# A change to a kernel

A Trainium2 kernel in raw Bass for eight cores. Each change is traced through the code before it is run; then its result is given, and at the end why.

## The inputs

From the reference program:

~~~python
D_MODEL = 1024
BATCH = 16
SEQ = 2048
DEPTH = 1
DEC_BATCH = 8
DEC_SEQ = 32
PAST_LEN = 1024
CHUNK = 64
PLE_DIM = 256
EPS = 1e-6
NEG_INF = -1e30
N_HEADS_A = 16
HEAD_DIM_A = 64
ATT_WIDTH = N_HEADS_A * HEAD_DIM_A
LEFT_CHUNKS = 8
ATT_PAST = LEFT_CHUNKS * CHUNK
BAND = ATT_PAST + CHUNK
REL_CLIP = 128
SSM_EXPAND = 2
D_INNER = SSM_EXPAND * D_MODEL
SSM_HEAD_DIM = 64
N_HEADS_S = D_INNER // SSM_HEAD_DIM
N_GROUPS = 4
HEADS_PER_GROUP = N_HEADS_S // N_GROUPS
D_STATE = 128
SSM_CONV = 4
CONV_DIM = D_INNER + 2 * N_GROUPS * D_STATE
D_FF = 3 * D_MODEL
FFN_CONV = 3
IN_SIZES = (ATT_WIDTH, ATT_WIDTH, ATT_WIDTH, D_INNER, CONV_DIM, N_HEADS_S, 2 * D_MODEL)
N_IN = 3 * ATT_WIDTH + D_INNER + CONV_DIM + N_HEADS_S + 2 * D_MODEL
def setup_inputs(seed: int = 0) -> dict:
    key = jax.random.key(seed)
    ks = jax.random.split(key, 40)
    f32 = jnp.float32
    def nrm(k, shape, s):
        return s * jax.random.normal(k, shape, f32)
    l_att = min(ATT_PAST, PAST_LEN)
    dt0 = jnp.exp(jax.random.uniform(ks[20], (DEPTH, N_HEADS_S), f32, math.log(1e-3), math.log(1e-1)))
    dt_bias = dt0 + jnp.log(-jnp.expm1(-dt0))
    a_log = jnp.log(jax.random.uniform(ks[21], (DEPTH, N_HEADS_S), f32, 1.0, 16.0))
    return {
        'x_prompt': nrm(ks[0], (BATCH, SEQ, D_MODEL), 1.0),
        'x_sample': nrm(ks[1], (DEC_BATCH, DEC_SEQ, D_MODEL), 1.0),
        'cache_k': nrm(ks[2], (DEPTH, DEC_BATCH, l_att, N_HEADS_A, HEAD_DIM_A), 1.0),
        'cache_v': nrm(ks[3], (DEPTH, DEC_BATCH, l_att, N_HEADS_A, HEAD_DIM_A), 1.0),
        'state_ssm': nrm(ks[4], (DEPTH, DEC_BATCH, N_HEADS_S, SSM_HEAD_DIM, D_STATE), 0.1),
        'state_conv_ssm': nrm(ks[5], (DEPTH, DEC_BATCH, SSM_CONV - 1, CONV_DIM), 1.0),
        'state_conv_ffn': nrm(ks[6], (DEPTH, DEC_BATCH, FFN_CONV - 1, 2 * D_FF), 1.0),
        'p_prompt': nrm(ks[7], (DEPTH, BATCH, SEQ, PLE_DIM), 1.0),
        'p_sample': nrm(ks[8], (DEPTH, DEC_BATCH, DEC_SEQ, PLE_DIM), 1.0),
        'g_mix': 1.0 + nrm(ks[9], (DEPTH, D_MODEL), 0.05),
        'w_in': nrm(ks[10], (DEPTH, D_MODEL, N_IN), D_MODEL ** -0.5),
        'b_gate': nrm(ks[11], (DEPTH, 2 * D_MODEL), 0.01),
        'g_q': 1.0 + nrm(ks[12], (DEPTH, HEAD_DIM_A), 0.05),
        'g_k': 1.0 + nrm(ks[13], (DEPTH, HEAD_DIM_A), 0.05),
        'rel_bias': nrm(ks[14], (DEPTH, N_HEADS_A, 2 * REL_CLIP + 1), 0.1),
        'conv_ssm_w': nrm(ks[15], (DEPTH, SSM_CONV, CONV_DIM), SSM_CONV ** -0.5),
        'conv_ssm_b': nrm(ks[16], (DEPTH, CONV_DIM), 0.01),
        'dt_bias': dt_bias,
        'a_log': a_log,
        'd_skip': 1.0 + nrm(ks[17], (DEPTH, N_HEADS_S), 0.1),
        'g_ssm': 1.0 + nrm(ks[18], (DEPTH, D_INNER), 0.05),
        'w_proj_a': nrm(ks[19], (DEPTH, ATT_WIDTH, D_MODEL), ATT_WIDTH ** -0.5),
        'w_proj_b': nrm(ks[22], (DEPTH, D_INNER, D_MODEL), D_INNER ** -0.5),
        'w_out': nrm(ks[23], (DEPTH, D_MODEL, D_MODEL), D_MODEL ** -0.5),
        'g_ffn': 1.0 + nrm(ks[24], (DEPTH, D_MODEL), 0.05),
        'w_up': nrm(ks[25], (DEPTH, D_MODEL, 2 * D_FF), D_MODEL ** -0.5),
        'ffn_conv_w': nrm(ks[26], (DEPTH, FFN_CONV, 2 * D_FF), FFN_CONV ** -0.5),
        'ffn_conv_b': nrm(ks[27], (DEPTH, 2 * D_FF), 0.01),
        'w_down': nrm(ks[28], (DEPTH, D_FF, D_MODEL), D_FF ** -0.5),
        'g_ple': 1.0 + nrm(ks[29], (DEPTH, D_MODEL), 0.05),
        'w_ple_gate': nrm(ks[30], (DEPTH, D_MODEL, D_MODEL), D_MODEL ** -0.5),
        'w_ple': nrm(ks[31], (DEPTH, PLE_DIM, D_MODEL), PLE_DIM ** -0.5),
    }
~~~

## The kernel

This version passes the check below. Parts that the changes do not touch are left out, as marked.

~~~python
import numpy as np
from contextlib import ExitStack
import concourse.bass as bass
import concourse.mybir as mybir
from concourse.bass_utils import run_bass_kernel_spmd
F32 = mybir.dt.float32
BF16 = mybir.dt.bfloat16
AF = mybir.ActivationFunctionType
ALU = mybir.AluOpType
AX = mybir.AxisListType
EPS = 1e-6
D = 1024
# ... lines 13 to 16 left out
for _name, _w in [('gmix', 8), ('gffn', 8), ('gple', 8), ('gq', 1), ('gk', 1), ('bgate', 16), ('cw', 96), ('cb', 24),
                  ('fw', 144), ('fb', 48), ('dtb', 32), ('alog', 32), ('dskip', 16), ('gssm', 16), ('ch', 16)]:
# ... lines 19 to 24 left out
    def at(self, t, u=0, back=0):
        return self.handle, self.step * max(0, t * self.per + u + 1 - back)
    def inc(self, t, u=0):
        assert self.count == t * self.per + u, (self.handle, self.count, t, u)
        self.count += 1
        return self.handle, self.step
class Tile:
    def __init__(self, t, kind, s, ti, NT):
        self.t, self.s, self.ti = t, s, ti
        self.sample = kind == 's'
        self.bs = 32 if self.sample else 128
        self.nb = 1 if self.sample else 4
        self.ncol = self.bs * self.nb
        self.first = self.sample or ti == 0
        self.last = self.sample or ti == NT - 1
        self.t0 = 0 if self.sample else ti * 512
# ... lines 41 to 45 left out
        else:
            groups = []
            for kbs in ([(-1,), (0,), (-4, 1), (-3, 2), (-2, 3)] if ti else [(0,), (1, 3), (2,)]):
                c, g = 0, []
                for kb in kbs:
                    q0, q1 = max(kb, 0), min(kb + 4, 3)
                    g.append((self.cur if kb >= 0 else 1 - self.cur, kb % 4, 128, q0, q1 - q0 + 1, c, kb - q0 + 4))
                    c += 128 * (q1 - q0 + 1)
                groups.append(g)
        for g in groups:
            near, far = [], []
            for (_, _, nk, q0, n, c, k) in g:
# ... lines 58 to 61 left out
                elif k == 3:
# ... lines 63 to 67 left out
def build(SEQ, NSEQ=2, SAMPLE=True):
# ... lines 69 to 110 left out
    W_V, W_Q, W_DT, W_X, W_Z = 0, 2, 6, (7, 8, 10, 11, 13, 15), (9, 12, 14, 16)
# ... lines 112 to 116 left out
    W_PB = len(plan)
# ... lines 118 to 129 left out
        for (wap, r0, nk, c0, ncol) in plan[j]:
# ... lines 131 to 141 left out
    for i, T in enumerate([T for T in tiles if T.last]):
        T.e = i
    NTILES = len(tiles)
    n = 0
    for T in tiles:
        T.ub = n
        n += 8 * T.nu
    stg_base, n = [], 0
    for T in tiles:
        if T.last:
            stg_base.append(n)
            n += 8 + 2 * T.nb
    with ExitStack() as st:
        def sb(name, shape, dt):
            return st.enter_context(nc.sbuf_tensor(name, list(shape), dt))
        def sig(name, per, step=1):
            return Sig(st.enter_context(nc.semaphore(name)), per, step)
        xt = sb("xt", [128, 4, D], F32)
        hTw = sb("hTw", [128, 8, 516], BF16)
        hT = hTw[:, :, 4:516]
# ... lines 162 to 174 left out
        uhalo = sb("uhalo", [128, 48, 2], F32)
        cst = sb("cst_sb", [128, NCST], F32)
        mk = sb("mk_sb", [128, 6, 128], BF16)
        identf = sb("identf", [128, 128], F32)
# ... lines 179 to 184 left out
        PS = st.enter_context(nc.psum_tensor("PS", [128, 4096], F32))
        def bank(i):
            return PS[:, i * 512:(i + 1) * 512]
        def bankb(i):
            return PS[:, i * 512:(i + 1) * 512].bitcast(BF16)
        def C(name, i=0, n=1):
            return cst[:, _off[name] + i:_off[name] + i + n]
# ... lines 192 to 195 left out
        aneg = C('alog', 0, 32)
# ... lines 197 to 202 left out
        def sc2(i):
            return PS[:, i * 1024:(i + 1) * 1024].rearrange("p (h c) -> p h c", h=2)
# ... lines 205 to 211 left out
        t1 = R1[:, :, :].rearrange("p c t -> p (c t)").bitcast(F32)[:, 0:4096].rearrange("p (c t) -> p c t", c=8)
# ... lines 213 to 230 left out
        def x_tm(T, b):
            return kTb[1 - T.cur][:, :, :].rearrange("p c t -> p (c t)")[:, (b % 2) * 2048:(b % 2 + 1) * 2048]
        def yg(T, b):
            return vb[1 - T.cur][:, :, :].rearrange("p b c -> p (b c)")[:, (b % 2) * 2048:(b % 2 + 1) * 2048]
        def dg(T):
            return vb[1 - T.cur][:, :, :].rearrange("p b c -> p (b c)")[:, 4096:4224]
        exo_all = sm[:, 0:384].rearrange("p (b c) -> p b c", c=96)
        a_hi_all = sm[:, 384:448].bitcast(BF16)
        a_lo_all = sm[:, 448:512].bitcast(BF16)
        ssy = ssb[:, 8:16]
        tmpB = [scr_f(i * 2048, 512) for i in range(2)]
        cac = [[scr_f(o, 512) for o in (4096 + k * 4096, 6144 + k * 4096, k * 2048)] for k in range(2)]
        gl = [scr_f(12288 + i * 2048, 512) for i in range(2)]
        pet = scr_b(16384, 1024).rearrange("p (c t) -> p c t", c=2)
        def cv2(i):
# ... lines 246 to 251 stand in the diff
        l_cst, l_mk, l_id, l_bx = (sig(n, 1, 16) for n in ("l_cst", "l_mk", "l_id", "l_bx"))
        l_hst, l_ck = (sig(n, 1, 16) for n in ("l_hst", "l_ck"))
        l_cv = sig("l_cv", 4, 16)
        l_w = [sig("l_w%d" % i, 1, 16) for i in range(NSLOT)]
        o_w = [sig("o_w%d" % i, 1, 16) for i in range(NSLOT)]
        l_x = [sig("l_x%d" % i, 1, 16) for i in range(4)]
        l_xr = [sig("l_xr%d" % i, 1, 16) for i in range(4)]
        o_y = [sig("o_y%d" % i, 1, 16) for i in range(4)]
        l_pe = sig("l_pe", 1, 16)
# ... lines 261 to 267 stand in the diff
        d_past = sig("d_past", 4)
        p_qk, a_qsq, p_qn, a_qln, a_qrs, d_qk = (sig(n, 16) for n in ("p_qk", "a_qsq", "p_qn", "a_qln", "a_qrs", "d_qk"))
        d_knf, p_kt, a_kst = (sig(n, 8) for n in ("d_knf", "p_kt", "a_kst"))
        p_v, a_v, d_vst = (sig(n, 8) for n in ("p_v", "a_v", "d_vst"))
        p_z, a_z = sig("p_z", 16), sig("a_z", 16)
        p_x, a_xc, d_xt, a_xs = sig("p_x", 24), sig("a_xc", 24), sig("d_xt", 72), sig("a_xs", 24)
        p_dt, d_dt = sig("p_dt", 1), sig("d_dt", 1)
        p_sc, a_ex, d_pt, p_pv = (sig(n, 1) for n in ("p_sc", "a_ex", "d_pt", "p_pv"))
        a_dln, a_drc, d_ya = (sig(n, 8) for n in ("a_dln", "a_drc", "d_ya"))
        a_dt, d_ac, p_cum, a_cum, d_spl, d_w2 = sig("a_dt", 3), sig("d_ac", 4), sig("p_cum", 2), sig("a_cum", 1), sig("d_spl", 10), sig("d_w2", 1)
        l_seg, l_sc = sig("l_seg", 16, 16), sig("l_sc", 8, 16)
        o_seg = sig("o_seg", 1, 16)
        p_cb, a_cb, p_xm, a_xm = sig("p_cb", 4), sig("a_cb", 4), sig("p_xm", 12), sig("a_xm", 12)
        p_seg, a_dec, d_xw, d_m, p_y, p_yo, p_st = (sig(n, 16) for n in ("p_seg", "a_dec", "d_xw", "d_m", "p_y", "p_yo", "p_st"))
        d_tm, d_yv, g_yg, g_hd, d_hs, a_hb = (sig(n, 16) for n in ("d_tm", "d_yv", "g_yg", "g_hd", "d_hs", "a_hb"))
# ... lines 283 to 289 stand in the diff
        def w_loads(i):
            return sum(len(plan[k]) if k < NPLAN else 1 for k in range(i % NSLOT, i + 1, NSLOT))
        def last_use(t, j):
            T = tiles[t]
            if j < W_Q:
                return p_v.at(t, (j + 1) * T.nb - 1)
            if j < W_DT:
                return p_qk.at(t, 4 * (j - W_Q) + 3)
            if j == W_DT:
                return p_dt.at(t)
            if j in W_X:
                return p_x.at(t, 4 * W_X.index(j) + 3)
            if j in W_Z:
                return p_z.at(t, (W_Z.index(j) + 1) * T.nb - 1)
            if j < W_PA:
                return p_g.at(t, 4 * (j - W_G) + 3)
# ... lines 306 to 311 left out
            if j < W_D:
                return p_u.at(t, 4 * (j - W_U) + 3)
# ... lines 314 to 317 left out
        def pe_program(pe):
            def mm_fm(out, slot, c, src, ncol, nk=8, koff=0, start=True, stop=True):
                ins = None
                for kc in range(nk):
                    ins = pe.matmul(out, lhsT=slot[:, kc, c * 128:(c + 1) * 128], rhs=src[:, koff + kc, 0:ncol],
                                    start=(start and kc == 0), stop=(stop and kc == nk - 1))
                return ins
            def mm_tm(out, slot, src, b, bs, nk=8, ncols=512, koff=0, start=True, stop=True):
                ins = None
                for kc in range(nk):
                    ins = pe.matmul(out, lhsT=src[:, koff + kc, b * 128: b * 128 + bs], rhs=slot[:, kc, 0:ncols],
                                    start=(start and kc == 0), stop=(stop and kc == nk - 1))
# ... lines 330 to 334 left out
            def rms_T(T, w, b):
# ... lines 336 to 339 left out
                for kc in range(8):
                    ins = pe.transpose(out=bankb(6 + b % 2)[:, kc * 128: kc * 128 + T.bs], in_=xnb[b % 2][0:T.bs, kc * 128:(kc + 1) * 128],
                                       identity=identb[0:T.bs, 0:T.bs])
                ins.then_inc(*p_xT.inc(T.t, u))
            def qk_norm(T, c):
# ... lines 345 to 348 left out
                if c >= 8 and T.last:
# ... lines 350 to 352 left out
                    for b in range(T.nb):
                        ins = pe.transpose(out=bank(4)[0:T.bs, b * 128:(b + 1) * 128], in_=knf[:, T.cols(b)], identity=identf[:, :])
                    ins.then_inc(*p_kt.inc(T.e, c - 8))
            def v_proj(T):
                nb = T.nb
                if T.t > 0 and tiles[T.t - 1].last:
                    pe.wait_ge(*a_end.at(tiles[T.t - 1].e, 5))
                for u in range(2 * nb):
                    blk, b = divmod(u, nb)
                    if b == 0:
                        slot = weights(T, W_V + blk)
                    if blk == 0:
                        pe.wait_ge(*d_hT.at(T.t, b))
                    if u >= 2:
                        pe.wait_ge(*a_v.at(T.t, u - 2))
                        if T.last:
                            pe.wait_ge(*d_vst.at(T.e, u - 2))
                    elif u == 1 and nb == 1:
                        pe.wait_ge(*a_v.at(T.t, 0))
                    mm_tm(bank(4 + u % 2)[0:T.bs, :], slot, hT, b, T.bs).then_inc(*p_v.inc(T.t, u))
            def qk(T):
                t, ncol = T.t, T.ncol
                for c in range(16):
                    if c % 4 == 0:
                        slot = weights(T, W_Q + c // 4)
                    if c == 0 and t > 0:
                        pe.wait_ge(*d_p.at(t - 1, 15))
                    elif c == 2:
                        pe.wait_ge(*a_v.at(t, 2 * T.nb - 1))
                        if T.last:
                            pe.wait_ge(*d_vst.at(T.e, 2 * T.nb - 1))
                    elif c >= 4:
                        pe.wait_ge(*d_qk.at(t, c - 4))
                    mm_fm(bank((0, 1, 5, 6)[c % 4])[:, 0:ncol], slot, c % 4, hT, ncol).then_inc(*p_qk.inc(t, c))
# ... lines 387 to 389 left out
            def z_unit(T, u):
                blk, b = divmod(u, T.nb)
                slot = weights(T, W_Z[blk])
                if u >= 2:
                    pe.wait_ge(*a_z.at(T.t, u - 2))
                mm_tm(bank(6 + u % 2)[0:T.bs, :], slot, hT, b, T.bs).then_inc(*p_z.inc(T.t, u))
            def dt_proj(T):
                slot, ins = weights(T, W_DT), None
                for b in range(T.nb):
                    ins = mm_tm(bank(3)[0:T.bs, 32 * b:32 * b + 32], slot, hT, b, T.bs, ncols=32)
                ins.then_inc(*p_dt.inc(T.t))
            def conv_half(T, pair, slot, c, width, half):
                t0, ins = 5 - width + 256 * half, None
                for kc in range(8):
                    ins = pe.matmul(cv2(pair)[:, half, 0:255 + width], lhsT=slot[:, kc, c * 128:(c + 1) * 128],
                                    rhs=hTw[:, kc, t0:t0 + 255 + width], start=(kc == 0), stop=(kc == 7))
                return ins
            def conv_sample(T, pair, slot, c, width, q0, row):
                pe.transpose(out=cv2(pair)[:, 0, 0:width - 1], in_=row, identity=identf[q0:q0 + width - 1, q0:q0 + width - 1])
                ins = None
                for kc in range(8):
                    ins = pe.matmul(cv2(pair)[:, 0, width - 1:width + 31], lhsT=slot[:, kc, c * 128:(c + 1) * 128], rhs=hTw[:, kc, 4:36],
                                    start=(kc == 0), stop=(kc == 7))
                return ins
            def x_proj(T):
# ... lines 415 to 417 left out
                if T.last:
# ... lines 419 to 421 left out
                for c in range(24):
                    slot = weights(T, W_X[c // 4])
                    if c >= 3:
                        pe.wait_ge(*d_xt.at(t, 3 * (c - 3) + 2))
                    if T.sample:
                        q0 = 32 * (c // 8)
                        conv_sample(T, c % 3, slot, c % 4, 4, q0, xt[q0:q0 + 3, 1, (c % 8) * 128:(c % 8 + 1) * 128]).then_inc(*p_x.inc(t, c))
                    else:
                        conv_half(T, c % 3, slot, c % 4, 4, 0)
                        conv_half(T, c % 3, slot, c % 4, 4, 1).then_inc(*p_x.inc(t, c))
                    for u in z_after(T, c):
                        z_unit(T, u)
            def scores(T, j):
# ... lines 435 to 440 left out
                for (sl, bk, nk, q0, n, c, k) in T.units[j % T.nu][0]:
                    for half in range(2):
                        p0 = half * 64
                        ins = pe.matmul(sc2(j % 2)[0:nk, half, c: c + n * nq], lhsT=kTb[sl][p0:p0 + 64, hp, bk * 128: bk * 128 + nk],
                                        rhs=qT[p0:p0 + 64, hp, q0 * 128: q0 * 128 + n * nq], start=True, stop=True, skip_group_check=True)
                ins.then_inc(*p_sc.inc(T.ub + j))
            def values(T, j):
# ... lines 448 to 451 left out
                elif first and hp == 1:
                    pe.wait_ge(*a_cum.at(T.t, 1 if T.sample else 0))
                    pe.wait_ge(*d_spl.at(T.t, 9))
                elif first and T.last and hp == 0:
                    pe.wait_ge(*a_kst.at(T.e, 7))
                ins = None
                for i, (sl, bk, nk, q0, n, c, k) in enumerate(T.units[j % T.nu][0]):
                    cols, w, start = slice(q0 * 128, q0 * 128 + n * nq), n * nq, first and i == 0
# ... lines 460 to 483 left out
            def ssd_sums(T):
# ... lines 485 to 496 left out
                pe.transpose(out=bank(7)[0:n, 128:128 + nt], in_=lnd[0:nt, 0:n], identity=identf[0:nt, 0:nt]).then_inc(*p_cum.inc(t, 1))
            def ssd_cb(T, b):
# ... lines 499 to 501 left out
                elif b > 0:
# ... lines 503 to 509 left out
            def ssd_x(T, b, k):
# ... lines 511 to 516 left out
                for i, c in enumerate(((16, 17, 18, 19, 0, 1, 2, 3), range(4, 12), range(12, 16))[k]):
                    ins = pe.transpose(out=bankb(4)[0:nt, i * 128:(i + 1) * 128], in_=R1[:, c, cb], identity=identb)
# ... lines 519 to 555 left out
            def ssd_yT(T, b, k):
                t, nt, nb = T.t, T.bs, T.nb
                bk = 4 + k if b == nb - 1 else 4
                if k == 0:
# ... lines 560 to 562 left out
                    elif b + 2 < nb:
# ... lines 564 to 566 left out
                elif b < nb - 1:
# ... lines 568 to 573 left out
            def gate(T, c):
                if c >= 2:
                    pe.wait_ge(*a_gt.at(T.t, c - 2))
                mm_fm(bank(2 + c % 2)[:, 0:T.ncol], weights(T, W_G + c // 4), c % 4, hT, T.ncol).then_inc(*p_g.inc(T.t, c))
            def proj_a(T, c):
# ... lines 579 to 581 left out
                elif c >= 2:
# ... lines 583 to 612 left out
            def merge(T):
                t, ncol, bs, nb = T.t, T.ncol, T.bs, T.nb
                pe.wait_ge(*d_yb.at(t, 4 * nb - 1))
                for c in range(8):
                    if c % 2 == 0:
                        slot = weights(T, W_PB + c // 2).rearrange("p k (h n) -> p (k h) n", h=2)
                    if c < 2:
                        pe.wait_ge(*d_pa.at(t, 6 + c))
                    else:
                        pe.wait_ge(*d_pb.at(t, 2 * (c - 2)))
                    ins = None
                    for kc in range(16):
                        ins = pe.matmul(bank(c % 2)[:, 0:ncol], lhsT=slot[:, kc, (c % 2) * 128:(c % 2 + 1) * 128], rhs=ybT[:, 0:nb, kc, 0:bs], start=(kc == 0), stop=(kc == 15))
                    ins.then_inc(*p_pb.inc(t, c))
                pe.wait_ge(*d_pb.at(t, 15))
                slots = [weights(T, W_O + half) for half in range(2)]
                for u in range(2 * nb):
                    b, half = divmod(u, 2)
                    if u >= 2:
                        pe.wait_ge(*d_o.at(t, u - 2))
                    mm_tm(bank(u % 2)[0:bs, :], slots[half], mT, b, bs).then_inc(*p_o.inc(t, u))
                    if half == 0 and b >= 2:
# ... lines 635 to 640 stand in the diff
                if T.sample:
                    pe.wait_ge(*l_uh.at(0, 2))
                    pe.wait_ge(*d_hT.at(t, 2 * nb - 1))
                else:
                    pe.wait_ge(*d_hT.at(t, nb + 1))
                for c in range(24):
# ... lines 647 to 654 stand in the diff
                        if u >= 4:
# ... lines 656 to 666 stand in the diff
                        pe.wait_ge(*g_gu.at(t, 8 * kg + 7))
                        for b in range(nb):
                            if half == 1 and kg == 0:
                                pe.wait_ge(*d_d.at(t, b))
                            elif kg == 0 and b % 2 == 0:
                                pe.wait_ge(*d_ut.at(t, 2 * (44 + b // 2) + 1))
                            ins = mm_tm(bank(b)[0:bs, :], slot, R1, b, bs, koff=8 * kg, start=(kg == 0), stop=(kg == 2))
                            if kg == 2:
                                ins.then_inc(*p_d.inc(t, half * nb + b))
                            elif b == nb - 1:
                                ins.then_inc(*p_dk.inc(t, 2 * half + kg))
            def ple(T, N):
                t, bs, nb = T.t, T.bs, T.nb
                rms_T(T, 2, 0)
                pe.wait_ge(*l_pe.at(t))
                for u in range(2 * nb):
                    half, b = divmod(u, nb)
                    if b == 0:
                        slotg = weights(T, W_P + 2 * half)
                    if u == 0:
                        slotp = weights(T, W_P + 1)[:, 0:4, :].rearrange("p (k h) n -> p h k n", h=2)
                    if half == 0:
                        if b + 1 < nb:
                            rms_T(T, 2, b + 1)
                        pe.wait_ge(*d_hT.at(t, 2 * nb + b))
# ... lines 692 to 694 left out
                    elif u == 1 and nb == 1:
                        pe.wait_ge(*d_p.at(t, 0))
                    mm_tm(bank(bg)[0:bs, :], slotg, hT, b, bs)
                    mm_tm(bank(bg + 1)[0:bs, :], slotp[:, half], pet, b, bs, nk=2).then_inc(*p_p.inc(t, u))
                    if half == 1 and N is not None and b < N.nb:
                        rms_T(N, 0, b)
            def states_out(T):
                e = T.e
                pe.wait_ge(*d_p.at(T.t, 4 * T.nb - 1))
                for q in range(4):
                    ins = None
                    for k in range(4):
                        c = 4 * q + k
                        ins = pe.transpose(out=bank(q)[:, k * 128:(k + 1) * 128], in_=hst[:, c * 128:(c + 1) * 128], identity=identf[:, :])
                    ins.then_inc(*p_end.inc(e, q))
                pe.transpose(out=bank(4)[0:72, 0:128], in_=xhalo[:, :, :].rearrange("p c r -> p (c r)"), identity=identf[:, :]).then_inc(*p_end.inc(e, 4))
                pe.transpose(out=bank(5)[0:96, 0:128], in_=uhalo[:, :, :].rearrange("p c r -> p (c r)"), identity=identf[:, :]).then_inc(*p_end.inc(e, 5))
# ... lines 712 to 715 left out
            for T in tiles:
# ... lines 717 to 725 left out
                if T.last:
                    states_out(T)
        def act_program(act):
            def rms_A(T, w, b):
                t, u, bs = T.t, T.nb * (w - 1) + b, T.bs
                sc = ssb[:, 4 * (b % 2):4 * (b % 2) + 4]
                if w == 1:
                    act.wait_ge(*d_o.at(t, 2 * b + 1))
# ... lines 734 to 737 left out
                act.activation(out=junk[0:bs, :], in_=xt[0:bs, b, :], func=AF.Square, accum_out=sc[0:bs, 0:1]).then_inc(*a_sq.inc(t, u))
                act.wait_ge(*a_sq.at(t, u))
                act.activation(out=sc[0:bs, 1:2], in_=sc[0:bs, 0:1], func=AF.Ln, scale=1.0 / D, bias=EPS).then_inc(*a_rln.inc(t, u))
                act.wait_ge(*a_rln.at(t, u))
                act.activation(out=sc[0:bs, 2:3], in_=sc[0:bs, 1:2], func=AF.Exp, scale=-0.5).then_inc(*a_rms.inc(t, u))
# ... lines 743 to 747 left out
            def rms_rs(T):
                bs, nb = T.bs, T.nb
                act.wait_ge(*a_sq0.at(T.t, nb - 1))
                act.activation(out=ssb[0:bs, 20:20 + nb], in_=ssb[0:bs, 16:16 + nb], func=AF.Ln, scale=1.0 / D, bias=EPS).then_inc(*a_ln0.inc(T.t))
                act.wait_ge(*a_ln0.at(T.t))
                act.activation(out=ssb[0:bs, 24:24 + nb], in_=ssb[0:bs, 20:20 + nb], func=AF.Exp, scale=-0.5).then_inc(*a_rms0.inc(T.t))
# ... lines 754 to 757 left out
            def qk_B(T, c):
# ... lines 759 to 761 left out
                act.activation(out=rs[i][:, 0:ncol], in_=bank(2 + 5 * i)[:, 0:ncol], func=AF.Ln, scale=1.0 / 64, bias=EPS).then_inc(*a_qln.inc(t, c))
                act.wait_ge(*a_qln.at(t, c))
                act.activation(out=rs[i][:, 0:ncol], in_=rs[i][:, 0:ncol], func=AF.Exp, scale=-0.5).then_inc(*a_qrs.inc(t, c))
                if c >= 8 and T.last:
# ... lines 766 to 769 left out
                    act.activation(out=stg[0:T.bs, n % 2, 0:T.nb * 128], in_=bank(4)[0:T.bs, 0:T.nb * 128], func=AF.Copy).then_inc(*a_kst.inc(T.e, c - 8))
            def v_evac(T):
                for u in range(2 * T.nb):
                    blk, b = divmod(u, T.nb)
                    act.wait_ge(*p_v.at(T.t, u))
                    act.activation(out=vbh[T.cur][0:T.bs, b, 8 * blk:8 * blk + 8, 0:64], in_=bank(4 + u % 2)[0:T.bs, :].rearrange("p (h d) -> p h d", d=64), func=AF.Copy).then_inc(*a_v.inc(T.t, u))
# ... lines 776 to 782 left out
            def x_conv(T):
                t = T.t
                for c in range(24):
                    act.wait_ge(*p_x.at(t, c))
                    act.wait_ge(*a_xs.at(t, c, back=3))
                    act.activation(out=cv_out(T, cacc[c % 3]), in_=cv_in(T, c % 3, 0), func=AF.Identity, scale=C('cw', c * 4), bias=C('cb', c)).then_inc(*a_xc.inc(t, c))
# ... lines 789 to 793 left out
            def dt_in(T):
# ... lines 795 to 799 left out
                act.activation(out=dtv, in_=lnx[0:nt, 0:n], func=AF.Ln, bias=1.0).then_inc(*a_dt.inc(t, 1))
# ... lines 801 to 808 left out
            def att_den(T, m):
# ... lines 810 to 814 left out
                act.activation(out=rden[m % 2][:, 0:T.ncol], in_=rden[m % 2][:, 0:T.ncol], func=AF.Exp, scale=-1.0).then_inc(*a_drc.inc(T.t, m))
            def attention(T):
                dt_in(T)
                for j in range(8 * T.nu):
# ... lines 819 to 823 left out
                    if T.sample:
                        act.activation(out=pT[j % 3][:, :, 0:128], in_=sc2(j % 2)[:, :, 0:128], func=AF.Exp, scale=0.125)
                        act.activation(out=pT[j % 3][0:32, :, 128:160], in_=sc2(j % 2)[0:32, :, 128:160], func=AF.Exp, scale=0.125).then_inc(*a_ex.inc(u))
                    else:
                        act.activation(out=pT[j % 3][:, :, 0:w], in_=sc2(j % 2)[:, :, 0:w], func=AF.Exp, scale=0.125).then_inc(*a_ex.inc(u))
# ... lines 829 to 836 left out
            def ssd_cb(T, b):
# ... lines 838 to 841 left out
                act.activation(out=cbm[b % 2][0:nt, :].rearrange("p (g i) -> p g i", g=4)[:, :, 0:nt],
                               in_=bank(4)[0:nt, :].rearrange("p (g i) -> p g i", g=4)[:, :, 0:nt], func=AF.Copy).then_inc(*a_cb.inc(t, b))
            def ssd_x(T, b, k):
# ... lines 845 to 849 left out
                if k == 0:
                    act.activation(out=bm_tm[b % 2][0:nt, :], in_=bankb(4)[0:nt, 0:512], func=AF.Copy)
                    act.activation(out=x[0:nt, 0:512], in_=bankb(4)[0:nt, 512:1024], func=AF.Copy).then_inc(*a_xm.inc(t, u))
                elif k == 1:
                    act.activation(out=x[0:nt, 512:1536], in_=bankb(4)[0:nt, :], func=AF.Copy).then_inc(*a_xm.inc(t, u))
                else:
                    act.activation(out=x[0:nt, 1536:2048], in_=bankb(4)[0:nt, 0:512], func=AF.Copy).then_inc(*a_xm.inc(t, u))
# ... lines 857 to 862 left out
            def ssd_hb(T, u):
# ... lines 864 to 866 left out
                act.activation(out=hbf[:, g * 512:(g + 1) * 512], in_=hst[:, g * 512:(g + 1) * 512], func=AF.Copy).then_inc(*a_hb.inc(T.t, u))
            def gate(T, c):
                th = stg[:, c % 2, 0:T.ncol]
                act.wait_ge(*p_g.at(T.t, c))
                if c == 0 and T.last:
# ... lines 872 to 875 left out
                act.activation(out=th, in_=bank(2 + c % 2)[:, 0:T.ncol], func=AF.Tanh, scale=0.5, bias=C('bgate', c)).then_inc(*a_gt.inc(T.t, c))
                act.wait_ge(*a_gt.at(T.t, c))
                act.activation(out=gates[:, c, 0:T.ncol], in_=th, func=AF.Copy, scale=0.5, bias=0.5).then_inc(*a_g.inc(T.t, c))
            def ssd_norm(T, b):
# ... lines 880 to 888 left out
                act.activation(out=sc[:, 1:2], in_=sc[:, 0:1], func=AF.Ln, scale=1.0 / 2048, bias=EPS).then_inc(*a_ssy.inc(t, 2 * b))
                act.wait_ge(*a_ssy.at(t, 2 * b))
                act.activation(out=sc[:, 2:3], in_=sc[:, 1:2], func=AF.Exp, scale=-0.5).then_inc(*a_ssy.inc(t, 2 * b + 1))
# ... lines 892 to 911 left out
                    if g == 1 and b > 0:
                        ssd_norm(T, b - 1)
                    for c in range(4 * u // nb, 4 * (u + 1) // nb):
                        gate(T, c)
                ssd_norm(T, nb - 1)
                ssd_hb(T, 4 * nb - 1)
            def merge(T):
                for b in range(T.nb):
                    rms_A(T, 1, b)
            def gelu(T, c):
                act.wait_ge(*d_ut.at(T.t, 4 * c + 3))
                if c >= 2:
                    act.wait_ge(*g_gu.at(T.t, c - 2))
                act.activation(out=gl[c % 2][:, 0:T.ncol], in_=cac[0][c % 3][:, 0:T.ncol], func=AF.Gelu_apprx_tanh).then_inc(*a_gl.inc(T.t, c))
            def ffn(T):
                t = T.t
# ... lines 928 to 937 stand in the diff
                for b in range(T.nb):
                    rms_A(T, 2, b)
            def ple(T, N):
                for u in range(2 * T.nb):
                    b, i = u % T.nb, (u % T.nb) % 2
                    act.wait_ge(*p_p.at(T.t, u))
                    if u >= 2:
                        act.wait_ge(*d_p.at(T.t, 2 * (u - 2) + 1))
                    elif u == 1 and T.nb == 1:
                        act.wait_ge(*d_p.at(T.t, 1))
                    act.activation(out=sgt[i][0:T.bs, :], in_=bank(2 * i)[0:T.bs, :], func=AF.Sigmoid).then_inc(*a_p.inc(T.t, u))
                    if N is not None:
                        if u < N.nb:
                            rms_sq(N, u)
                        if u == 3:
                            rms_rs(N)
            def states_out(T):
                e = T.e
                for q in range(6):
                    w, rows = (512, 128) if q < 4 else (128, 72 if q == 4 else 96)
                    act.wait_ge(*p_end.at(e, q))
                    act.activation(out=est[0:rows, q * 512:q * 512 + w], in_=bank(q)[0:rows, 0:w], func=AF.Copy).then_inc(*a_end.inc(e, q))
# ... lines 960 to 966 left out
            for T in tiles:
                if T.sample:
                    act.wait_ge(*l_hst.at(0))
                    act.activation(out=hbf[:], in_=hst[:], func=AF.Copy).then_inc(*a_init.inc(0))
# ... lines 971 to 982 left out
                if T.last:
                    states_out(T)
        def dve_program(dve):
            def rms_A(T, w, b):
# ... lines 987 to 991 left out
                else:
                    sc = ssb[:, 4 * (b % 2):4 * (b % 2) + 4]
                    dve.wait_ge(*a_rms.at(t, u - T.nb))
                    dve.tensor_scalar(out=xnb[b % 2][0:bs, :], in0=xt[0:bs, b, :], scalar1=sc[0:bs, 2:3], scalar2=None, op0=ALU.mult).then_inc(*d_xn.inc(t, u))
            def rms_B(T, w, b):
# ... lines 997 to 999 left out
                if w < 2 and b == 0 and not T.sample:
                    dve.wait_ge(*d_past.at(t, 2 * w, back=1))
                    if w == 0 and T.first:
                        dve.wait_ge(*d_p0.at(T.s))
                    dve.tensor_copy(out=hTw[:, :, old[w]], in_=past[:, :, 4 * w:4 * w + 3 - w]).then_inc(*d_past.inc(t, 2 * w))
                dve.tensor_tensor(out=hT[:, :, b * 128: b * 128 + bs], in0=bankb(6 + b % 2).rearrange("p (k t) -> p k t", k=8)[:, :, 0:bs],
                                  in1=C(('gmix', 'gffn', 'gple')[w], 0, 8).unsqueeze(2).to_broadcast([128, 8, bs]), op=ALU.mult).then_inc(*d_hT.inc(t, u))
# ... lines 1007 to 1010 left out
            def qk(T, c):
                t, ncol, i = T.t, T.ncol, c % 2
                src, g = bank((0, 1, 5, 6)[c % 4])[:, 0:ncol], C('gk' if c >= 8 else 'gq')
                dst = qT[:, c, 0:ncol] if c < 8 else kTb[T.cur][:, c - 8, 0:ncol]
                dve.wait_ge(*a_qrs.at(t, c))
                if c == 0 and t > 0 and tiles[t - 1].last:
                    dve.wait_ge(*o_end.at(tiles[t - 1].e, 5))
                if c >= 8 and T.last:
# ... lines 1019 to 1029 left out
            def x_conv(T):
# ... lines 1031 to 1034 left out
                dve.tensor_tensor(out=dtr[0:T.bs, 0:T.nb, :], in0=bank(3)[0:T.bs, 0:32 * T.nb].rearrange("p (b c) -> p b c", c=32),
                                  in1=C('dtb', 0, 32)[0:T.bs, :].unsqueeze(1).to_broadcast([T.bs, T.nb, 32]), op=ALU.add).then_inc(*d_dt.inc(t))
                for c in range(24):
                    dve.wait_ge(*a_xc.at(t, c))
                    if T.last:
                        dve.tensor_copy(out=xhalo[:, c, :], in_=cv2(c % 3)[:, 0 if T.sample else 1, n:n + 3])
                    for k in range(3):
                        if k:
                            dve.wait_ge(*d_xt.at(t, 3 * c + k - 1))
                        dve.scalar_tensor_tensor(out=cv_out(T, cacc[c % 3]), in0=cv_in(T, c % 3, k + 1), scalar=C('cw', c * 4 + k + 1),
                                                 in1=cv_out(T, cacc[c % 3]), op0=ALU.mult, op1=ALU.add).then_inc(*d_xt.inc(t, 3 * c + k))
            def att_p(T, j):
# ... lines 1047 to 1051 left out
                for (c, w, e0, nk) in T.units[j % T.nu][1]:
                    pv = p[0:nk, :, c:c + w]
                    ins = dve.tensor_tensor(out=pv, in0=pv, in1=Et[0:nk, 2 * hp:2 * hp + 2, e0:e0 + w], op=ALU.mult)
# ... lines 1055 to 1139 left out
            def ssd_yb(T, b, k):
# ... lines 1141 to 1143 left out
                dve.tensor_tensor(out=ybT[:, b, 4 * k:4 * k + 4, 0:nt], in0=bank(bk).rearrange("p (k t) -> p k t", k=4)[:, :, 0:nt],
                                  in1=C('gssm', 4 * k, 4).unsqueeze(2).to_broadcast([128, 4, nt]), op=ALU.mult).then_inc(*d_yb.inc(t, 4 * b + k))
            def proj_a(T, c):
                dve.wait_ge(*p_pa.at(T.t, c))
                dve.wait_ge(*a_g.at(T.t, c))
                dve.tensor_tensor(out=t1[:, c, 0:T.ncol], in0=bank(c % 2)[:, 0:T.ncol], in1=gates[:, c, 0:T.ncol], op=ALU.mult).then_inc(*d_pa.inc(T.t, c))
# ... lines 1150 to 1168 left out
            def merge(T):
                t, ncol, bs, nb = T.t, T.ncol, T.bs, T.nb
                dve.wait_ge(*a_g.at(t, 15))
                for c in range(8):
# ... lines 1173 to 1175 left out
                    dve.tensor_tensor(out=tmpB[c % 2][:, 0:ncol], in0=bank(c % 2)[:, 0:ncol], in1=gates[:, 8 + c, 0:ncol], op=ALU.mult).then_inc(*d_pb.inc(t, 2 * c))
                    dve.wait_ge(*d_pb.at(t, 2 * c))
                    dve.tensor_tensor(out=mT[:, c, 0:ncol], in0=t1[:, c, 0:ncol], in1=tmpB[c % 2][:, 0:ncol], op=ALU.add).then_inc(*d_pb.inc(t, 2 * c + 1))
                for u in range(2 * nb):
                    b, half = divmod(u, 2)
                    dve.wait_ge(*p_o.at(t, u))
                    if half == 0:
                        dve.wait_ge(*l_x[b].at(t))
                    xs = xt[0:bs, b, half * 512:(half + 1) * 512]
                    dve.tensor_tensor(out=xs, in0=xs, in1=bank(u % 2)[0:bs, :], op=ALU.add).then_inc(*d_o.inc(t, u))
                    if half == 0 and b >= 1:
                        rms_A(T, 1, b - 1)
                    if half == 1 and b >= 2:
                        rms_B(T, 1, b - 2)
                if nb > 1:
                    rms_B(T, 1, nb - 2)
# ... lines 1192 to 1208 stand in the diff
                    dve.wait_ge(*p_d.at(t, u))
                    xs = xt[0:bs, b, half * 512:(half + 1) * 512]
                    dve.tensor_tensor(out=xs, in0=xs, in1=bank(b)[0:bs, :], op=ALU.add).then_inc(*d_d.inc(t, u))
                    if half == 1:
                        if b >= 2:
                            rms_B(T, 2, b - 2)
                        rms_A(T, 2, b)
                for b in range(max(0, nb - 2), nb):
                    rms_B(T, 2, b)
            def ple(T, N):
                t, bs, nb = T.t, T.bs, T.nb
                for u in range(2 * nb):
                    half, b = divmod(u, nb)
                    i = b % 2
                    dve.wait_ge(*a_p.at(t, u))
                    dve.tensor_tensor(out=sgt[i][0:bs, :], in0=sgt[i][0:bs, :], in1=bank(2 * i + 1)[0:bs, :], op=ALU.mult).then_inc(*d_p.inc(t, 2 * u))
                    dve.wait_ge(*d_p.at(t, 2 * u))
                    xs = xt[0:bs, b, half * 512:(half + 1) * 512]
                    dve.tensor_tensor(out=xs, in0=xs, in1=sgt[i][0:bs, :], op=ALU.add).then_inc(*d_p.inc(t, 2 * u + 1))
                    if N is not None:
# ... lines 1229 to 1234 left out
            def first_norm(T, b0):
                if T.first and not T.sample:
                    dve.memset(past[:], 0.0).then_inc(*d_p0.inc(T.s))
# ... lines 1238 to 1241 left out
            dve.tensor_tensor(out=tmpE, in0=tmpE, in1=C('ch', 0, 16).unsqueeze(2).to_broadcast([128, 16, 256]), op=ALU.subtract).then_inc(*d_const.inc(0, 0))
            dve.wait_ge(*a_const.at(0, 0))
            dve.memset(Et[64:128, :, 0:64], 0.0).then_inc(*d_const.inc(0, 1))
            dve.wait_ge(*a_const.at(0, 1))
            dve.tensor_scalar(out=aneg, in0=aneg, scalar1=-1.0, scalar2=None, op0=ALU.mult).then_inc(*d_const.inc(0, 2))
            dve.tensor_scalar(out=C('bgate', 0, 16), in0=C('bgate', 0, 16), scalar1=0.5, scalar2=None, op0=ALU.mult).then_inc(*d_const.inc(0, 3))
            dve.wait_ge(*l_mk.at(0))
            dve.tensor_tensor(out=dskT[:], in0=identb.unsqueeze(1).to_broadcast([128, 16, 128]), in1=C('dskip', 0, 16).unsqueeze(2).to_broadcast([128, 16, 128]),
                              op=ALU.mult).then_inc(*d_const.inc(0, 4))
            dve.wait_ge(*d_const.at(0, 3))
            first_norm(tiles[0], 0)
            for b in range(4):
                rms_B(tiles[0], 0, b)
                if b < 2:
                    rms_A(tiles[0], 0, b + 2)
            for T in tiles:
                if T.first and not T.sample:
                    if T.s > 0:
# ... lines 1260 to 1265 stand in the diff
                    qk(T, c)
                x_conv(T)
                attention(T)
                ssd(T)
                merge(T)
                ffn(T)
                ple(T, tiles[T.t + 1] if T.t + 1 < NTILES else None)
        def pool_program(pool):
            issued = [0]
            def load_weights(T, upto):
                while issued[0] < min(T.t * NPLAN + upto, NTILES * NPLAN):
                    i = issued[0]
                    issued[0] += 1
                    (t, j), s = divmod(i, NPLAN), i % NSLOT
                    if i >= NSLOT:
# ... lines 1281 to 1291 left out
            def ssd_hd(T, u):
                g = u % 4
                hv = hst[:, g * 512:(g + 1) * 512].rearrange("p (h d) -> p h d", h=8)
                if u == 0:
                    pool.wait_ge(*a_cum.at(T.t, 1 if T.sample else 0))
                    if T.sample:
                        pool.wait_ge(*l_hst.at(0))
                        pool.wait_ge(*a_init.at(0))
                    elif T.first:
                        pool.wait_ge(*d_init.at(T.s, 0))
# ... lines 1302 to 1309 left out
            def geglu(T, c):
                pool.wait_ge(*a_gl.at(T.t, c))
                pool.wait_ge(*d_ut.at(T.t, 4 * c + 3))
                pool.tensor_tensor(out=R1[:, c, 0:T.ncol], in0=gl[c % 2][:, 0:T.ncol], in1=cac[1][c % 3][:, 0:T.ncol], op=ALU.mult).then_inc(*g_gu.inc(T.t, c))
# ... lines 1314 to 1317 left out
            for T in tiles:
# ... lines 1319 to 1333 left out
                else:
                    pool.dma_start(out=pet[:], in_=ppT[T.s, :, T.t0:T.t0 + 512].rearrange("(c p) t -> p c t", p=128)).then_inc(*l_pe.inc(T.t))
# ... lines 1336 to 1342 left out
        def sp_program(sp):
            def x_load(T, b):
                if T.sample:
                    if b == 0:
                        sp.dma_start(out=xt[0:32, 0, :], in_=xsm).then_inc(*l_x[0].inc(T.t))
                else:
                    sp.dma_start(out=xt[:, b, :], in_=xp[T.s, T.t0 + b * 128: T.t0 + (b + 1) * 128, :]).then_inc(*l_x[b].inc(T.t))
            def xr_load(T, b):
                if T.sample:
                    sp.dma_start(out=xr[0:32, 0, :], in_=xsm).then_inc(*l_xr[0].inc(T.t))
                else:
                    sp.dma_start(out=xr[:, b, :], in_=xp[T.s, T.t0 + b * 128: T.t0 + (b + 1) * 128, :]).then_inc(*l_xr[b].inc(T.t))
# ... lines 1355 to 1385 left out
            def y_store(T, N):
                if N is not None:
# ... lines 1388 to 1390 left out
                if T.sample:
                    sp.wait_ge(*d_p.at(T.t, 3))
                    sp.dma_start(out=ysm, in_=xt[0:32, 0, :]).then_inc(*o_y[0].inc(T.t))
                    return
                for b in range(4):
                    sp.wait_ge(*d_p.at(T.t, 2 * (4 + b) + 1))
                    sp.dma_start(out=yp[T.s, T.t0 + b * 128: T.t0 + (b + 1) * 128, :], in_=xt[:, b, :]).then_inc(*o_y[b].inc(T.t))
                if N is not None:
# ... lines 1399 to 1401 left out
            def states_store(T):
                sd, cd, fd = (ssms[0], cssms[0], cffns[0]) if T.sample else (ssmp[T.s], cssmp[T.s], cffnp[T.s])
                for q in range(6):
# ... lines 1405 to 1407 left out
                    elif q == 4:
# ... lines 1409 to 1413 left out
            sp.dma_start(out=identf[:], in_=mk_d[:, 0:128]).then_inc(*l_id.inc(0))
# ... lines 1415 to 1419 left out
            for T in tiles:
                if T.sample:
# ... lines 1422 to 1425 left out
                    for i in range(3):
                        sp.dma_start(out=xt[32 * i:32 * i + 3, 1, :], in_=st_conv[:, 1024 * i:1024 * (i + 1)]).then_inc(*l_xh.inc(0, i))
                        sp.dma_start(out=xt[32 * i:32 * i + 2, 2:4, :], in_=st_ffn[:, 2048 * i:2048 * (i + 1)].rearrange("p (a c) -> p a c", a=2)).then_inc(*l_uh.inc(0, i))
                if T.t == 0:
                    spill(0, W_DT)
                if T.last:
# ... lines 1432 to 1438 left out
                if T.last:
# ... lines 1440 to 1452 left out
def _consts(g_mix, g_ffn, g_ple, g_q, g_k, b_gate, conv_ssm_w, conv_ssm_b, ffn_conv_w, ffn_conv_b, dt_bias, a_log, d_skip, g_ssm, rel_bias):
# ... lines 1454 to 1465 left out
    fw = np.asarray(ffn_conv_w, np.float32)
    cst[:, _off['fw']:_off['fw'] + 144] = fw.T.reshape(48, 128, 3).transpose(1, 0, 2).reshape(128, 144)
    cst[:, _off['fb']:_off['fb'] + 48] = fm(ffn_conv_b, 48)
# ... lines 1469 to 1473 left out
    cst[:, _off['ch']:_off['ch'] + 16] = tab[:, 256][None, :]
# ... lines 1475 to 1541 left out
~~~

## The check

Each version is built for the chip and then run in the instruction-level simulator with its race detector on. The run must end, and the outputs must be finite and agree with the reference within bounds. A version can fail by a data race, a semaphore race, a deadlock, NaN or inf, wrong values, a read of memory that it has not written, or a refusal by the build. The simulator fills memory that was never written with NaN and refuses most reads of bytes that still belong to an earlier tile. The race detector takes semaphore waits and drains, with what follows from them, as order. Queue order serves between TensorE's matmuls and transposes, except in the row-tile case below; on another engine it does not order a compute instruction's write after an earlier compute instruction's read, whatever the distance. It also counts as data races, when nothing orders them, two engines on one PSUM bank and 32-partition quadrant, reads included; two matmuls from different row tiles of one tiling mode into one bank and quadrant; and two Pool instructions in which different Q7 cores both read or both write the same 16 partitions, the cores being counted from each operand's start partition. A wait on an engine's compute instruction covers its earlier compute instructions. Most reads of SBUF or PSUM bytes last written under another tensor's name are refused, padding included.

## Change 1, to the kernel above

~~~diff
--- before.py
+++ after.py
@@ -246,6 +246,9 @@
             return PS[:, i * 1024:(i + 1) * 1024].rearrange("p (h c) -> p h c", h=2)
         def cv_in(T, i, k):
             return cv2(i)[:, 0, k:k + 32] if T.sample else cv2(i)[:, :, k:k + 256]
+        def fcv(T, i, k, n=None):
+            o = (2 * i + 1) * 512 - 2 + k
+            return PS[:, o:o + (T.ncol if n is None else n)]
         def cv_out(T, buf):
             return buf[:, 0:32] if T.sample else buf.rearrange("p (h t) -> p h t", h=2)
         sgt = [scr_f(8192 + i * 2048, 512) for i in range(2)]
@@ -261,7 +264,7 @@
         o_st = [sig("o_st%d" % i, 1, 16) for i in range(2)]
         l_xh, l_uh = sig("l_xh", 3, 16), sig("l_uh", 3, 16)
         d_const, a_const = sig("d_const", 5), sig("a_const", 2)
-        d_init, d_p0, a_init = sig("d_init", 2), sig("d_p0", 1), sig("a_init", 1)
+        d_init, d_p0, a_init = sig("d_init", 3), sig("d_p0", 1), sig("a_init", 1)
         a_sq0, a_ln0, a_rms0 = sig("a_sq0", 4), sig("a_ln0", 1), sig("a_rms0", 1)
         a_sq, a_rln, a_rms = (sig(n, 8) for n in ("a_sq", "a_rln", "a_rms"))
         d_xn, p_xT, d_hT = (sig(n, 12) for n in ("d_xn", "p_xT", "d_hT"))
@@ -283,7 +286,8 @@
         a_ss, a_ssy, d_dg, p_ybT, d_yb = sig("a_ss", 4), sig("a_ssy", 8), sig("d_dg", 4), sig("p_ybT", 16), sig("d_yb", 16)
         p_g, a_gt, a_g, p_pa, d_pa, p_pb, d_pb = (sig(n, k) for n, k in (("p_g", 16), ("a_gt", 16), ("a_g", 16), ("p_pa", 8), ("d_pa", 8), ("p_pb", 8), ("d_pb", 16)))
         p_o, d_o = sig("p_o", 8), sig("d_o", 8)
-        p_u, a_uc, d_ut, a_gl, g_gu = sig("p_u", 48), sig("a_uc", 48), sig("d_ut", 96), sig("a_gl", 24), sig("g_gu", 24)
+        p_u, a_uh, a_uc, d_ut, a_gl, g_gu = sig("p_u", 48), sig("a_uh", 48), sig("a_uc", 48), sig("d_ut", 96), sig("a_gl", 24), sig("g_gu", 24)
+        a_uo = sig("a_uo", 48)
         p_d, p_dk, d_d = sig("p_d", 8), sig("p_dk", 4), sig("d_d", 8)
         p_p, a_p, d_p = sig("p_p", 8), sig("a_p", 8), sig("d_p", 16)
         p_end, a_end, o_end = sig("p_end", 6), sig("a_end", 6), sig("o_end", 6, 16)
@@ -635,6 +639,11 @@
                         rms_T(T, 1, b - 2)
                 for b in range(max(0, nb - 2), nb):
                     rms_T(T, 1, b)
+            def ffn_cols(T, pair, slot, c, t0, t1):
+                ins = None
+                for kc in range(8):
+                    ins = pe.matmul(fcv(T, pair, 2 + t0, t1 - t0), lhsT=slot[:, kc, c * 128:(c + 1) * 128], rhs=hT[:, kc, t0:t1], start=(kc == 0), stop=(kc == 7))
+                return ins
             def ffn(T):
                 t, ncol, bs, nb = T.t, T.ncol, T.bs, T.nb
                 pe.wait_ge(*d_o.at(t, 2 * nb - 1))
@@ -647,8 +656,8 @@
                     if c % 2 == 0:
                         slot = weights(T, W_U + c // 2).rearrange("p k (h n) -> p (k h) n", h=2)
                     if c == 0 and not T.sample:
-                        for u in range(4):
-                            conv_half(T, u, slot[:, 8 * (u % 2):8 * (u % 2) + 8, :], u // 2, 3, 0)
+                        for u in range(3):
+                            ffn_cols(T, u, slot[:, 8 * (u % 2):8 * (u % 2) + 8, :], u // 2, 0, 256)
                         pe.wait_ge(*d_hT.at(t, 2 * nb - 1))
                     for k in range(2):
                         u, ch = 2 * c + k, 24 * k + c
@@ -656,11 +665,8 @@
                             pe.wait_ge(*d_ut.at(t, 2 * (u - 4) + 1))
                         if T.sample:
                             q0 = 32 * (ch // 16)
-                            conv_sample(T, u % 4, slot[:, 8 * k:8 * k + 8, :], c % 2, 3, q0, xt[q0:q0 + 2, 2 + ch % 16 // 8, (ch % 8) * 128:(ch % 8 + 1) * 128]).then_inc(*p_u.inc(t, u))
-                        else:
-                            if u >= 4:
-                                conv_half(T, u % 4, slot[:, 8 * k:8 * k + 8, :], c % 2, 3, 0)
-                            conv_half(T, u % 4, slot[:, 8 * k:8 * k + 8, :], c % 2, 3, 1).then_inc(*p_u.inc(t, u))
+                            pe.transpose(out=fcv(T, u % 4, 0, 2), in_=xt[q0:q0 + 2, 2 + ch % 16 // 8, (ch % 8) * 128:(ch % 8 + 1) * 128], identity=identf[q0:q0 + 2, q0:q0 + 2])
+                        ffn_cols(T, u % 4, slot[:, 8 * k:8 * k + 8, :], c % 2, 256 if u < 3 and not T.sample else 0, ncol).then_inc(*p_u.inc(t, u))
                 for half in range(2):
                     for kg in range(3):
                         slot = weights(T, W_D + 3 * half + kg)
@@ -928,10 +934,19 @@
                 for c in range(24):
                     for k in range(2):
                         u, ch = 2 * c + k, 24 * k + c
+                        if not T.sample:
+                            if u >= 4:
+                                act.wait_ge(*d_ut.at(t, 2 * (u - 4) + 1))
+                            elif u == 0:
+                                act.wait_ge(*d_o.at(t, 2 * T.nb - 1))
+                            act.activation(out=fcv(T, u % 4, 0, 2), in_=uhalo[:, ch, :], func=AF.Copy).then_inc(*a_uh.inc(t, u))
                         act.wait_ge(*p_u.at(t, u))
+                        if not T.sample:
+                            act.wait_ge(*a_uh.at(t, u))
+                        act.activation(out=uhalo[:, ch, :], in_=fcv(T, u % 4, T.ncol, 2), func=AF.Copy).then_inc(*a_uo.inc(t, u))
                         if c >= 3:
                             act.wait_ge(*g_gu.at(t, c - 3))
-                        act.activation(out=cv_out(T, cac[k][c % 3]), in_=cv_in(T, u % 4, 0), func=AF.Identity, scale=C('fw', ch * 3), bias=C('fb', ch)).then_inc(*a_uc.inc(t, u))
+                        act.activation(out=cac[k][c % 3][:, 0:T.ncol], in_=fcv(T, u % 4, 0), func=AF.Identity, scale=C('fw', ch * 3), bias=C('fb', ch)).then_inc(*a_uc.inc(t, u))
                     if c >= 1:
                         gelu(T, c - 1)
                 gelu(T, 23)
@@ -1192,17 +1207,15 @@
                 rms_A(T, 1, nb - 1)
                 rms_B(T, 1, nb - 1)
             def ffn(T):
-                t, bs, nb, n = T.t, T.bs, T.nb, 32 if T.sample else 256
+                t, bs, nb = T.t, T.bs, T.nb
                 for c in range(24):
                     for k in range(2):
-                        u, ch, acc = 2 * c + k, 24 * k + c, cv_out(T, cac[k][c % 3])
+                        u, ch, acc = 2 * c + k, 24 * k + c, cac[k][c % 3][:, 0:T.ncol]
                         dve.wait_ge(*a_uc.at(t, u))
-                        if T.last:
-                            dve.tensor_copy(out=uhalo[:, ch, :], in_=cv2(u % 4)[:, 0 if T.sample else 1, n:n + 2])
                         for tap in range(1, 3):
                             if tap == 2:
                                 dve.wait_ge(*d_ut.at(t, 2 * u))
-                            dve.scalar_tensor_tensor(out=acc, in0=cv_in(T, u % 4, tap), scalar=C('fw', ch * 3 + tap),
+                            dve.scalar_tensor_tensor(out=acc, in0=fcv(T, u % 4, tap), scalar=C('fw', ch * 3 + tap),
                                                      in1=acc, op0=ALU.mult, op1=ALU.add).then_inc(*d_ut.inc(t, 2 * u + tap - 1))
                 for u in range(2 * nb):
                     half, b = divmod(u, nb)
@@ -1260,6 +1273,7 @@
                         dve.wait_ge(*a_end.at(T.s - 1, 5))
                     dve.memset(hst[:], 0.0).then_inc(*d_init.inc(T.s, 0))
                     dve.memset(hbf[:], 0.0).then_inc(*d_init.inc(T.s, 1))
+                    dve.memset(uhalo[:], 0.0).then_inc(*d_init.inc(T.s, 2))
                 if T.last:
                     v_out(T)
                 for c in range(16):
~~~

### Trace

1. Hunks in order.
 - `fcv(T, i, k, n)`: a PSUM view from column (2i+1)*512-2+k, so k=0 starts two columns before bank 2i+1.
 - `d_init`: 2 to 3 per sequence.
 - New semaphores `a_uh` and `a_uo`, 48 per tile.
 - PE `ffn_cols`: matmuls into `fcv(..., 2 + t0, ...)`.
 - PE `ffn`: early work for three u instead of four; the sample transposes its halo rows to `fcv(.,0,2)`.
 - ACT `ffn`: copies `uhalo` to PSUM, saves the new tail to `uhalo`, and reads tap 0 through `fcv`.
 - DVE `ffn`: drops its `uhalo` copy; taps 1 and 2 read `fcv`.
 - DVE start of a sequence: memset of `uhalo`.

2. Geometry. For i=0, k=0 the start is 510, so the halo is in columns 510-511 of bank 0 and x[0..511] in bank 1. For i=3, k=2 the range is 3584 to 4096, the end of PS. The tail `fcv(T,3,512,2)` is 4094 to 4096. Tap k reads x[t-2+k], the old order of taps. A matmul starts at column 0 of an odd bank and spans at most 512, or at column 256 and spans 256, so it stays in one bank. Only ACT and DVE reads cross from bank 2i to 2i+1. In bounds.

3. PE early part: u=0,1,2 write banks 1, 3, 5 from `hT[:, kc, 0:256]` after `pe.wait_ge(*d_hT.at(t, nb + 1))`, which covers blocks 0 and 1. Are those banks free? Bank 1 was last read by the DVE residual add, and `pe.wait_ge(*d_o.at(t, 2 * nb - 1))` precedes. Bank 3 was read by ACT's tanh in `gate`; DVE waits `a_g.at(t, 15)` before `d_o`, so the same wait covers it. Bank 5's last reader is a DVE `ssd_yb` step, ahead of `d_o` on DVE. The norm transposes use banks 6 and 7, which the three do not touch. u=3, in bank 7, comes after `d_hT.at(t, 2 * nb - 1)`, when DVE has read banks 6 and 7.

4. Two groups in one bank: for u=0 columns 0:256 are started and stopped, then columns 256:512 start again. The Trainium skill's PSUM page says `first_mm` clears the bits of the whole bank but not the data; the first group is complete, so nothing is lost. For u=3 and later the group is 0:512. Slots: u=2 early uses `slot[:, 0:8]` with column 1, and at c=1, k=0 the loop uses `c % 2` = 1 with the same slot. They agree.

5. ACT halo write, u=0: bank 0 columns 510-511 after `act.wait_ge(*d_o.at(t, 2 * T.nb - 1))`. The last projection in bank 0 is u=6 and DVE has added it by then. At the same time PE writes banks 1, 3, 5, 6, 7 only. For u=1,2,3 (banks 2, 4, 6) no new wait is printed. Can bank 6 still be read by DVE's `rms_B(T, 1, 2)`? ACT has by then passed `p_u.at(t, 0)`, whose matmul follows PE's wait on `d_hT(2nb-1)`, so every `rms_B` read of banks 6 and 7 is complete. Closed by that chain.

6. Middle trip, u=4: ACT waits `d_ut.at(t, 1)`, that is, tap 2 of u=0, and writes bank 0 again. DVE's reads of u=0 are then complete. ACT's own earlier read of bank 0 also needs order, because queue order does not serve for a write after a read. DVE waited `a_uc(t,0)`, which covers that read and the `a_uo(t,0)` read before it, so `d_ut` carries both. PE writes bank 1 after its printed `if u >= 4` wait on the same count. ACT in bank 0 and PE in bank 1 are different banks.

7. Halo then tap 0, both on ACT: `act.wait_ge(*a_uh.at(t, u))` stands between the PSUM copy and the read through `fcv(T, u % 4, 0)`. The same wait orders the read of `uhalo[:, ch, :]` before the tail overwrites it. The tail reads columns 510-511 of the odd bank after `p_u(t,u)`. DVE's taps come after `a_uc`, so no DVE read meets an ACT read on the pair.

8. Does `uhalo` reach the next tile in order? `a_uo(t-1, u)` writes and the copy of tile t reads. At u=0 ACT waits `d_o(t, 2nb-1)`, a DVE instruction after DVE's wait on `a_uc(t-1, 47)`, which covers all of `a_uo(t-1)`. Later u follow on ACT after that wait. For the first tile of a sequence the memset is earlier DVE work than `d_o`. A first tile thus has zeros, the meaning of the old zeroed `past`.

9. Memset against the state output: PE transposes `uhalo` in `states_out`, with `p_end(e,5)`; ACT waits that before `a_end(e,5)`; DVE waits `a_end.at(T.s - 1, 5)` before the memsets. That closes the overwrite for s=1. PE's transpose needs the ACT tails: it waits `d_p(4nb-1)`, and DVE's final `d_p` waited `a_p`, later on ACT than every `a_uo`. The sample tile's ACT tails follow ACT's own `p_end` wait for the previous sequence. `d_init` per sequence is 0, 1, 2 in order, so `inc`'s assertion holds and `at(T.s, 0)` scales with it.

10. Sample: the fp32 transpose writes [128, 2] to columns 510-511 of bank 2i, the matmul 32 columns of bank 2i+1; both precede `p_u` on PE. Row tiles change with q0 (0, 32, 64), but two transposes into one bank are four u apart with a `d_ut` wait between. The full-height matmul is in another bank. `fcv(T,.,0)` reads 32 columns: 2 halo and 30 new, all written. The tail is columns 30-31, the last two of the 32.

11. Down projection: banks 0-1 wait `d_ut` of u=44 and banks 2-3 that of u=45; pairs 0 and 1 own those banks as before. No ACT write to a halo follows u=47. Liveness: ACT's u needs `d_ut` of u-4, which needs `a_uc(u-4)` and DVE's own tap 1 before it; PE's u needs the same; no cycle. The semaphore `a_uo` is never waited on, which harms nothing. ACT's fp32 write to PSUM is legal: the PSUM page asks for a 4-byte dtype, and `PS` is F32.

12. Weighing: no fault is found on any schedule followed. The riskiest new access is ACT's halo write into bank 2i while DVE or PE may still use the pair; it closes by `act.wait_ge(*d_ut.at(t, 2 * (u - 4) + 1))` and, at the start, by the `d_o` wait with `p_u(t,0)`. The carry in `uhalo` closes by `a_uh` and `d_o`. The forecast is a pass.

Verdict before the run: it passes the check (chance of passing: 88 in 100).

### Result

The version passed the check. It also gave the right result on a Trainium2 chip.

## Why change 1 passed

A near version failed with a data race:

~~~text
PsumBankConflict: PSUM bank conflict (core 0): DVE READ(PS) and the earlier Activation READ(PS) both use PSUM bank 1, partitions 0-31, and nothing orders them: the earlier instruction is Activation instruction #283 and engine DVE is only synchronized with Activation instructions through #282.
Prior Instruction I-29619 : ACT Activation out=[dt.float32@uhalo_set:[[96, 128], [1, 2]]] in=[dt.float32@PS_set+1022:[[4096, 128], [1, 2]], 0, 1, 0] func=ActivationFunctionType.Copy  update:S[a_uo]++1
[cut]
~~~

From that version to this one:

~~~diff
--- before.py
+++ after.py
@@ -664,5 +664,4 @@
                         if u >= 4:
                             pe.wait_ge(*d_ut.at(t, 2 * (u - 4) + 1))
-                            pe.wait_ge(*a_uo.at(t, u - 4))
                         if T.sample:
                             q0 = 32 * (ch // 16)
@@ -678,5 +677,4 @@
                             elif kg == 0 and b % 2 == 0:
                                 pe.wait_ge(*d_ut.at(t, 2 * (44 + b // 2) + 1))
-                                pe.wait_ge(*a_uo.at(t, 44 + b // 2))
                             ins = mm_tm(bank(b)[0:bs, :], slot, R1, b, bs, koff=8 * kg, start=(kg == 0), stop=(kg == 2))
                             if kg == 2:
@@ -946,8 +944,8 @@
                         if not T.sample:
                             act.wait_ge(*a_uh.at(t, u))
+                        act.activation(out=uhalo[:, ch, :], in_=fcv(T, u % 4, T.ncol, 2), func=AF.Copy).then_inc(*a_uo.inc(t, u))
                         if c >= 3:
                             act.wait_ge(*g_gu.at(t, c - 3))
                         act.activation(out=cac[k][c % 3][:, 0:T.ncol], in_=fcv(T, u % 4, 0), func=AF.Identity, scale=C('fw', ch * 3), bias=C('fb', ch)).then_inc(*a_uc.inc(t, u))
-                        act.activation(out=uhalo[:, ch, :], in_=fcv(T, u % 4, T.ncol, 2), func=AF.Copy).then_inc(*a_uo.inc(t, u))
                     if c >= 1:
                         gelu(T, c - 1)
~~~

The easiest break is the tail copy, an ACT read of the last two columns of bank 2i+1 while DVE reads that bank for its taps. DVE waits only `dve.wait_ge(*a_uc.at(t, u))` before tap 1, so the copy must be covered by `a_uc`. Here `.then_inc(*a_uo.inc(t, u))` stands before the activation that increments `a_uc`, and the check counts a wait on an engine's compute instruction as covering its earlier compute instructions.

In the near version the same copy came after the `a_uc` activation. The message names it: instruction #283 reads `PS_set+1022` for two elements, columns 1022-1023, the tail of u=0 in bank 1, while DVE is synchronized only through #282, likely the `a_uc` activation. The DVE reader is likely a tap of u=0. Both accesses are reads, which the check and the PSUM page alike count as a collision on one bank and quadrant.

The move also lets `d_ut` stand for the copy: DVE's taps follow `a_uc`, so PE's remaining wait on `d_ut` covers the tail read, and the two removed `a_uo` waits are not needed. Within ACT, `a_uh` orders the halo read of `uhalo` before its overwrite.

The trace in hindsight. The forecast was right. Step 7 decided it: "DVE's taps come after `a_uc`, so no DVE read meets an ACT read on the pair". Step 6 gave the reason that `a_uc` covers the earlier `a_uo` copy, and used it for the overwrite at u+4.

Step 8 holds: "DVE's wait on `a_uc(t-1, 47)`, which covers all of `a_uo(t-1)`" is true, and so is "For the first tile of a sequence the memset is earlier DVE work than `d_o`", read as said of the prompt sequences; the sample has no memset and no halo read.

The result settles the bank-pair doubt of steps 5 to 7. Step 3's bank 5 claim and step 9's `p_end` wait before the sample's tails rest partly on left-out lines.

To carry over. When an engine gains a PSUM read of a bank that another engine also reads, check that it stands before the compute instruction of the same engine whose semaphore the other engine waits on, or that another wait orders the two reads, since two engines' reads of one bank and quadrant already conflict when nothing orders them.
